# A change to a kernel

A Trainium2 kernel in raw Bass. Each change is traced through the code before it is run; then its result is given, and at the end why.

## The inputs

From the reference program:

~~~python
D_MODEL = 1024
BATCH = 1
SEQ = 256
DEPTH = 2
N_META = 16
GRID_W = 64
NORM_EPS = 1e-6
SC_WIDTH = D_MODEL // 2
SC_KERNEL = 3
GLA_HEADS = 4
GLA_DV = (D_MODEL // 2) // GLA_HEADS
GLA_DK = GLA_DV // 2
GLA_GATE_RANK = 16
GLA_GATE_TAU = 16.0
GLA_CHUNK = 64
MIX_SPLIT_SIZES = [SC_WIDTH] * 3 + [GLA_HEADS * GLA_DK] * 2 + [GLA_HEADS * GLA_DV] * 2 + [GLA_GATE_RANK] * 2
MIX_IN = sum(MIX_SPLIT_SIZES)
ATT_HEAD_DIM = 64
ATT_HEADS = D_MODEL // ATT_HEAD_DIM
ATT_KV_HEADS = 4
ATT_GROUP = ATT_HEADS // ATT_KV_HEADS
ATT_BLOCK = 128
ROPE_THETA = 10000.0
ATT_IN = ATT_HEADS * ATT_HEAD_DIM + 2 * ATT_KV_HEADS * ATT_HEAD_DIM
MOE_GROUPS = 4
MOE_EXPERTS_PER_GROUP = 8
N_EXPERTS = MOE_GROUPS * MOE_EXPERTS_PER_GROUP
MOE_TOP_K = 2
MOE_D_FF = 256
N_EVEN = (DEPTH + 1) // 2
N_ODD = DEPTH // 2
kernel_name = "hybrid_conv_gla_axialgqa_hmoe_encoder"
_drawn_inputs = setup_inputs
def setup_inputs(seed: int = 0) -> dict:
    key = jax.random.key(seed)
    ks = jax.random.split(key, 24)
    nrm = lambda k, shape, scale: jax.random.normal(k, shape, jnp.float32) * scale
    gain = lambda k, shape: 1.0 + 0.02 * jax.random.normal(k, shape, jnp.float32)
    D = D_MODEL
    return {
        "x": nrm(ks[0], (BATCH, SEQ, D), 1.0),
        "meta_tokens": nrm(ks[1], (N_META, D), 1.0),
        "norm_mix": gain(ks[2], (DEPTH, D)),
        "norm_ffn": gain(ks[3], (DEPTH, D)),
        "norm_final": gain(ks[4], (D,)),
        "sc_w_in": nrm(ks[5], (N_EVEN, D, MIX_IN), D ** -0.5),
        "sc_conv_w": nrm(ks[6], (N_EVEN, SC_KERNEL, SC_WIDTH), SC_KERNEL ** -0.5),
        "gla_w_gate_fwd": nrm(ks[7], (N_EVEN, GLA_GATE_RANK, GLA_HEADS * GLA_DK), GLA_GATE_RANK ** -0.5),
        "gla_b_gate_fwd": nrm(ks[8], (N_EVEN, GLA_HEADS * GLA_DK), 0.1),
        "gla_w_gate_bwd": nrm(ks[9], (N_EVEN, GLA_GATE_RANK, GLA_HEADS * GLA_DK), GLA_GATE_RANK ** -0.5),
        "gla_b_gate_bwd": nrm(ks[10], (N_EVEN, GLA_HEADS * GLA_DK), 0.1),
        "gla_norm_w": gain(ks[11], (N_EVEN, GLA_DV)),
        "sc_w_out": nrm(ks[12], (N_EVEN, SC_WIDTH + GLA_HEADS * GLA_DV, D), (SC_WIDTH + GLA_HEADS * GLA_DV) ** -0.5),
        "att_w_in": nrm(ks[13], (N_ODD, D, ATT_IN), D ** -0.5),
        "att_q_norm": gain(ks[14], (N_ODD, ATT_HEAD_DIM)),
        "att_k_norm": gain(ks[15], (N_ODD, ATT_HEAD_DIM)),
        "att_w_out": nrm(ks[16], (N_ODD, ATT_HEADS * ATT_HEAD_DIM, D), (ATT_HEADS * ATT_HEAD_DIM) ** -0.5),
        "moe_w_group": nrm(ks[17], (DEPTH, D, MOE_GROUPS), D ** -0.5),
        "moe_b_group": nrm(ks[18], (DEPTH, MOE_GROUPS), 0.01),
        "moe_w_expert": nrm(ks[19], (DEPTH, D, N_EXPERTS), D ** -0.5),
        "moe_b_expert": nrm(ks[20], (DEPTH, N_EXPERTS), 0.01),
        "moe_w_gate": nrm(ks[21], (DEPTH, N_EXPERTS, D, MOE_D_FF), D ** -0.5),
        "moe_w_up": nrm(ks[22], (DEPTH, N_EXPERTS, D, MOE_D_FF), D ** -0.5),
        "moe_w_down": nrm(ks[23], (DEPTH, N_EXPERTS, MOE_D_FF, D), MOE_D_FF ** -0.5),
    }
def setup_inputs(seed=0):
    import zlib
    import numpy as np
    out = dict(_drawn_inputs(seed))
    spreads = {}
    factors = {'norm_final': 2.876,
     'att_q_norm': 5.905,
     'att_k_norm': 8.0,
     'moe_b_group': 3.386,
     'moe_b_expert': 4.371}
    for name, (base, spread) in spreads.items():
        noise = np.random.default_rng([zlib.crc32(name.encode()), seed]).standard_normal(out[name].shape)
        drawn = base * np.exp(spread * noise) if base else spread * noise
        out[name] = __import__('jax').numpy.asarray(drawn.astype(out[name].dtype))
    for name, factor in factors.items():
        out[name] = (out[name] * factor).astype(out[name].dtype)
    return out
~~~

## The kernel

This version passes the check below. Parts that the changes do not touch are left out, as marked.

~~~python
import concourse.bass as bass
from concourse import mybir
from contextlib import ExitStack
def build_program(nc: bass.Bass, A: dict, out: bass.AP):
    f32 = mybir.dt.float32
    f32r = mybir.dt.float32r
    u32 = mybir.dt.uint32
    i32 = mybir.dt.int32
    ALU = mybir.AluOpType
    ACT = mybir.ActivationFunctionType
    X = mybir.AxisListType.X
    P = 128
    SEQ, D = A["x"].shape[1], A["x"].shape[2]
    NM = A["meta_tokens"].shape[0]
    T = NM + SEQ
    KC = D // P
    TILE_AT = [0, NM, NM + P]
    TILE_N = [NM, P, P]
    HEADS, DV, DK, C = 4, 128, 64, 64
    RANK = A["gla_w_gate_fwd"].shape[1]
    QH, KVH, HD = 16, 4, 64
    G, EPG, F = 4, 8, 256
    EPS = 1e-6
    TAU = 16.0
    W = 512
# ... lines 26 to 42 left out
    AT = {u: j for j, u in enumerate(UNITS)}
# ... lines 44 to 51 left out
        same = [16 * (2 if UNITS[i][0] == "gu" else 1) * (i <= j) for i in range(j % RING, NU, RING)]
# ... lines 53 to 55 left out
    with ctx:
        def sb(name, shape, dt=f32):
            return ctx.enter_context(nc.sbuf_tensor(name, shape, dt))
        made = {}
        def sem(name):
            if name not in made:
                made[name] = ctx.enter_context(nc.semaphore(name))
            return made[name]
# ... lines 64 to 66 left out
        with ExitStack() as plain:
            raw = [plain.enter_context(nc.sbuf_tensor(f"raw{i}", [P, UNIT], f32)) for i in range(RING)]
            hnT = plain.enter_context(nc.sbuf_tensor("hnT", [P, KC, T], f32))
            w_g_in = plain.enter_context(nc.sbuf_tensor("w_g_in", [P, KC, 2 * RANK], f32))
        mix_lo = [sb(f"mix_lo{i}", [P, UNIT], f32r) for i in range(RING)]
        hnT_hi = sb("hnT_hi", [P, KC, T], f32r)
        w_g_lo = sb("w_g_lo", [P, KC, 2 * RANK], f32r)
        consts = sb("consts", [P, A["consts"].shape[1]])
        rope = sb("rope", [P, 2, 3, 32])
        stats = sb("stats", [P, 5, 4, 3])
        w_g_hi = sb("w_g_hi", [P, KC, 2 * RANK], f32r)
        conv_w = sb("conv_w", [P, 3, 4])
        gla_gain = sb("gla_gain", [P, DV])
        qk_gain = sb("qk_gain", [P, 2, HD])
        w_route = [sb(f"w_route{l}", [P, KC, 36]) for l in range(2)]
        b_route = sb("b_route", [P, 2, 36])
        idx_g = sb("idx_g", [P, 3, 8], u32)
        idx_e = sb("idx_e", [P, 3, 8], u32)
        n_iter = sb("n_iter", [P, 3], i32)
        junk = sb("junk", [P, DV])
        att_max = sb("att_max", [P, 32])
# ... lines 88 to 94 stand in the diff
        moe_scratch = sb("moe_scratch", [P, 2250])
        w_hi = [sb(f"w_hi{i}", [P, UNIT], f32r) for i in range(BUFS)]
        w_lo = [sb(f"w_lo{i}", [P, UNIT], f32r) for i in range(BUFS)]
        x_hi = sb("x_hi", [P, KC, P], f32r)
        x_lo = sb("x_lo", [P, KC, P], f32r)
        heT_hi = sb("heT_hi", [P, 2, 2, P], f32r)
        heT_lo = sb("heT_lo", [P, 2, 2, P], f32r)
        ysum_hi = sb("ysum_hi", [P, D], f32r)
        ysum_lo = sb("ysum_lo", [P, D], f32r)
        selT = sb("selT", [P, T], f32r)
        spent = [0]
        area = [scratch]
        def carve(*shape):
            n = 1
            for s in shape:
                n *= s
            ap = area[0][:, spent[0]:spent[0] + n]
            spent[0] += n
            assert spent[0] <= area[0].shape[1], spent[0]
            if len(shape) == 2:
                return ap.rearrange("p (a b) -> p a b", a=shape[0])
            if len(shape) == 3:
                return ap.rearrange("p (a b c) -> p a b c", a=shape[0], b=shape[1])
            return ap
        ident = consts[:, 0:128]
# ... lines 120 to 124 left out
        before = consts[:, 640:768]
        ones = consts[:, 768:896]
        iota = consts[:, 896:1024]
        valid = consts[:, 1024:1027]
        z = carve(4, T + 2)
        conv = carve(4, T)
        gT = carve(1, T)[0:2 * RANK + 1, 0, :]
        wgate = carve(1, W)[0:2 * RANK + 1, 0, :]
        ya = carve(4, T)
        qT = carve(2, T)
        kT = carve(2, T)
        ktok = carve(3, 256)
        la = carve(3, W)
        decay = carve(4, 5)
        E = carve(4, T)
# ... lines 140 to 146 stand in the diff
        yb = kend
        v = hn[:, 0:3, 0:W]
        rs = hn[:, 0:3, W:2 * W]
        spent[0] = 0
        qs = carve(4, QH // 2, HD)
        ks = carve(3, KVH, HD)
        ks2 = carve(3, KVH, 2 * HD)
        vs = carve(3, KVH * HD)
        rot_dve = carve(2, QH // 2, HD)
        rot_pool = carve(2, QH // 2, HD)
        qT1 = carve(8, 2 * P)
        kT1 = carve(KVH, T)
        qsq = carve(2, QH, HD)
        ksq = rot_pool[:, :, :, :].rearrange("p a h d -> p (a h) d")[:, 0:3 * KVH, :]
        probs = carve(4, T)
# ... lines 162 to 184 left out
        B = [ctx.enter_context(nc.psum_tensor(f"bank{i}", [P, W], f32)) for i in range(8)]
        def chain(eng, name):
            n = [0]
            def link(ins):
                n[0] += 1
                ins.then_inc(sem(name), 1)
                eng.wait_ge(sem(name), n[0])
            return link
        block = ctx.enter_context(nc.Block())
        def upto(n):
            return sum(len(t) for t in NORM_TILES[:n])
        def hnT_count(n):
            return sum(len(t) * (1 if i % 2 else 2) for i, t in enumerate(NORM_TILES[:n]))
# ... lines 198 to 218 left out
            kind, count = MIX_READ[l][b]
            eng.wait_ge(sem("proj_ps"), PROJ[kind] + count)
        def scale_heads(link, ops, x, first, gn):
            n = x.shape[1]
            link(ops.tensor_tensor(x, x, hstat[:, 3, first:first + n].unsqueeze(2).to_broadcast([P, n, HD]), ALU.mult))
            link(ops.tensor_tensor(x, x, gn.unsqueeze(1).to_broadcast([P, n, HD]), ALU.mult))
        def rotate(link, ops, x, dst, t, tmp):
            nh = x.shape[1]
            ta, tb = tmp[:, 0, 0:nh, :], tmp[:, 1, 0:nh, :]
            x0, x1 = x[:, :, 0:HD:2], x[:, :, 1:HD:2]
            c = rope[:, 0, t, :].unsqueeze(1).to_broadcast([P, nh, 32])
            s = rope[:, 1, t, :].unsqueeze(1).to_broadcast([P, nh, 32])
            ops.tensor_tensor(ta[:, :, 0:32], x0, c, ALU.mult)
            ops.tensor_tensor(ta[:, :, 32:64], x1, s, ALU.mult)
            ops.tensor_tensor(tb[:, :, 0:32], x0, s, ALU.mult)
# ... lines 234 to 239 stand in the diff
            ops.tensor_tensor(w_lo[j % BUFS][:, :], raw[(MOE_SLOT0[l] + j) % RING][:, :], w_hi[j % BUFS][:, :].bitcast(f32),
                              ALU.subtract).then_inc(sem(f"{name}{l}"), 1)
        @block.sync
        def _(sp):
            sp.dma_start(h[:, 1, :], A["x"][0, 0:P, :]).then_inc(sem("h_in"), 16)
            sp.dma_start(h[:, 2, :], A["x"][0, P:2 * P, :]).then_inc(sem("h_in"), 16)
            sp.dma_start(h[0:NM, 0, :], A["meta_tokens"]).then_inc(sem("h_in"), 16)
            sp.dma_start(consts[:, :], A["consts"]).then_inc(sem("consts_in"), 16)
            sp.dma_start(gain[:, :], A["norm_mix"][0:1, :].broadcast_to([P, D])).then_inc(sem("gain0_in"), 16)
            def mix_block(l, b, half):
                slot = (MIX_SLOT0[l] + 2 * b + half) % RING
                dst = raw[slot][:, :].rearrange("p (c n) -> p c n", c=4)
                w_in, w_out = (A["sc_w_in"], A["sc_w_out"]) if l == 0 else (A["att_w_in"], A["att_w_out"])
                cols = MIX0_COLS if l == 0 else MIX1_COLS
                if b < len(cols):
                    src = w_in[0].rearrange("(p c) n -> p c n", c=KC)[:, :, cols[b]:cols[b] + W]
                else:
                    n = b - len(cols)
                    src = w_out[0].rearrange("(c p) n -> p c n", c=KC)[:, :, n * W:(n + 1) * W]
                sp.dma_start(dst, src[:, 4 * half:4 * half + 4, :]).then_inc(sem(f"mix_w{slot}"), 16)
            def unit(l, g, j):
                kind, e, half = UNITS[j]
                dst = raw[(MOE_SLOT0[l] + j) % RING]
                if kind == "gu":
                    gu = dst[:, :].rearrange("p (u c n) -> p u c n", u=2, c=4)
                    for u, name in enumerate(("moe_w_gate", "moe_w_up")):
                        src = A[name][l].rearrange("(g e) (p c) n -> g e p c n", g=G, c=KC)[bass.ds(g, 1), e, :, 4 * half:4 * half + 4, :]
                        sp.dma_start(gu[:, u], src.rearrange("g p c n -> p (g c) n")).then_inc(sem(f"raw{l}_{j % RING}"), 16)
                else:
                    src = A["moe_w_down"][l].rearrange("(g e) (p c) n -> g e p c n", g=G, c=2)[bass.ds(g, 1), e]
                    sp.dma_start(dst[:, :].rearrange("p (c n) -> p c n", c=2), src.rearrange("g p c n -> p (g c) n"))\
# ... lines 271 to 315 left out
        def _(pool):
# ... lines 317 to 326 left out
            pool.dma_start(gla_gain[:, :], A["gla_norm_w"].broadcast_to([P, DV])).then_inc(sem("gla_params_in"), 16)
# ... lines 328 to 330 left out
            for u in range(0, 2 * NMIX[0], 2):
                if u == 2 * NMIX[0] - 4:
                    pool.wait_ge(sem("feat_hi"), 1)
                    nc.gpsimd.tensor_tensor(hnT_lo[:, 0:4, :], ya[:, :, :], hnT_hi[:, 0:4, :].bitcast(f32), ALU.subtract).then_inc(sem("pool_step"), 1)
# ... lines 335 to 345 left out
            for n in range(1, 5):
                src = [None, A["norm_ffn"][0:1, :], A["norm_mix"][1:2, :], A["norm_ffn"][1:2, :],
                       A["norm_final"].rearrange("(a n) -> a n", a=1)][n]
                pool.wait_ge(sem("hn_ready"), upto(n))
                pool.dma_start(gain[:, :], src.broadcast_to([P, D])).then_inc(sem("gain_in"), 16)
# ... lines 351 to 379 left out
        def _(act):
            link = chain(act, "act_chain")
            def norm(n, steps=None):
                tiles = NORM_TILES[n]
                act.wait_ge(sem("clear"), 1)
                link(nc.scalar.activation(junk[:, 0:3], stats[:, n, 1, :], ACT.Sqrt))
                for i, t in enumerate(tiles):
                    wait_h(act, n, i, steps)
                    m = TILE_N[t]
                    nc.scalar.activation(hn[0:m, t, :], h[0:m, t, :], ACT.Square,
                                         accum_out=stats[0:m, n, 0, t:t + 1]).then_inc(sem("norm_ss"), 1)
                act.wait_ge(sem("norm_var"), n + 1)
                nc.scalar.activation(stats[:, n, 2, :], stats[:, n, 1, :], ACT.Sqrt).then_inc(sem("norm_std"), 1)
            def transposes_out(n):
                for i, t in enumerate(NORM_TILES[n]):
                    m = TILE_N[t]
                    for half in range(1 if n % 2 else 2):
                        act.wait_ge(sem("hnT_ps"), 2 * (upto(n) + i) + half + 1)
                        dst = hnT if n % 2 else hnT_hi
                        nc.scalar.activation(dst[:, 4 * half:4 * half + 4, TILE_AT[t]:TILE_AT[t] + m],
                                             B[half][:, :].rearrange("p (c n) -> p c n", c=4)[:, :, 0:m], ACT.Copy).then_inc(sem("hnT_act"), 1)
            def round_mix(l, b, half):
# ... lines 402 to 411 left out
                nc.scalar.activation(mix_hi[u % MIX_BUFS][:, :], raw[slots[-1]][:, :], ACT.Copy).then_inc(sem("mix_hi"), 1)
# ... lines 413 to 419 left out
            nc.scalar.activation(gT[0:2 * RANK, :], B[2][0:2 * RANK, 0:T], ACT.Copy).then_inc(sem("g_ev"), 1)
            for m in range(2):
                act.wait_ge(sem("proj_ps"), PROJ["q"] + m + 1)
                nc.scalar.activation(qT[:, m, :], B[3 + m][:, 0:T], ACT.Copy, scale=DK ** -0.5).then_inc(sem("q_ev"), 1)
            round_mix(0, 1, 1)
            round_mix(0, 2, 0)
            for t in range(3):
                n = TILE_N[t]
# ... lines 428 to 435 left out
            for t in range(3):
                n = TILE_N[t]
# ... lines 438 to 440 left out
                nc.scalar.activation(v[0:n, t, :], B[3 + t][0:n, :], ACT.Copy).then_inc(sem("v_ev"), 1)
            round_mix(0, 3, 0)
            for m in range(2):
                act.wait_ge(sem("kT_ps"), m + 1)
                nc.scalar.activation(kT[:, m, :], B[6 + m][:, 0:T], ACT.Copy).then_inc(sem("kT_ev"), 1)
            for t in range(3):
                n = TILE_N[t]
# ... lines 448 to 452 left out
            for m in range(4):
# ... lines 454 to 457 left out
                nc.scalar.activation(z[:, m, 1:T + 1], B[6 + m % 2][:, 0:T], ACT.Copy).then_inc(sem("ax_ev"), 1)
            for dm in range(4):
                act.wait_ge(sem("cum_ps"), dm + 1)
                act.wait_ge(sem("la_ready"), 3)
                nc.scalar.activation(E[:, dm, :], B[dm][:, 0:T], ACT.Exp).then_inc(sem("E_exp"), 1)
                nc.scalar.activation(Ei[:, dm, :], B[dm][:, 0:T], ACT.Exp, scale=-1.0).then_inc(sem("E_exp"), 1)
            for t in range(3):
                n = TILE_N[t]
                act.wait_ge(sem("kend_ps"), t + 1)
                nc.scalar.activation(kend[0:n, t, :], B[[4, 5, 0][t]][0:n, :], ACT.Exp).then_inc(sem("kend_exp"), 1)
            round_mix(0, 5, 0)
            round_mix(0, 5, 1)
            round_mix(0, 6, 0)
            act.wait_ge(sem("proj_ps"), PROJ["ab"] + 4)
            act.wait_ge(sem("ya_ready"), 4)
# ... lines 473 to 491 stand in the diff
                norm(n)
                transposes_out(n)
                round_weights(l, 0, 0)
                act.wait_ge(sem("gl_shift"), l + 1)
                tiles = NORM_TILES[n]
                a, b = tiles[0], tiles[-1] + 1
                nc.scalar.activation(expg[:, a:b, :], expg[:, a:b, :], ACT.Exp).then_inc(sem("gl_exp"), 1)
                round_weights(l, 0, 1)
                x_high(l, 0, 0)
                act.wait_ge(sem("top_diff"), l + 1)
                nc.scalar.activation(rstat[:, 4, a:b], rstat[:, 3, a:b], ACT.Exp).then_inc(sem("top_exp"), 1)
                x_high(l, 0, 1)
                act.wait_ge(sem("n_iter_ready"), l + 1)
                n_it = act.value_load(n_iter[0:1, l:l + 1], min_val=G, max_val=3 * G)
                nadd = 2 * len(tiles)
# ... lines 507 to 534 left out
            def x_high(l, it, half):
                act.wait_ge(sem(f"x_ps{l}"), 2 * it + half + 1)
                nc.scalar.activation(x_hi[:, 4 * half:4 * half + 4, :], B[half][:, :].rearrange("p (c n) -> p c n", c=4),
                                     ACT.Copy).then_inc(sem(f"x_hi{l}"), 1)
            def y_out(l, s, nadd):
                act.wait_ge(sem(f"w_used{l}"), s * NU + BUFS)
                act.wait_ge(sem(f"sc_ps{l}"), PRIMED + s * nadd)
                for half in range(2):
                    nc.scalar.activation(ysum_hi[:, half * W:(half + 1) * W], B[5 + half][:, :], ACT.Copy).then_inc(sem(f"y_hi{l}"), 1)
            def round_weights(l, it, j):
# ... lines 545 to 547 left out
                nc.scalar.activation(w_hi[j % BUFS][:, :], raw[(MOE_SLOT0[l] + j) % RING][:, :], ACT.Copy).then_inc(sem(f"w_hi{l}"), 1)
            def heT_high(l, it, e):
# ... lines 550 to 554 left out
                nc.scalar.activation(heT_hi[:, e % 2, :, :], B[4][:, 0:2 * P].rearrange("p (c n) -> p c n", c=2), ACT.Copy)\
# ... lines 556 to 562 left out
            def head_root(nth, lo, hi):
                act.wait_ge(sem("head_var"), nth)
                nc.scalar.activation(hstat[:, 2, lo:hi], hstat[:, 1, lo:hi], ACT.Sqrt).then_inc(sem("head_std"), 1)
            def q_raw(n, i):
# ... lines 567 to 569 left out
                nc.scalar.activation(qs[:, 2 * n + i], qb, ACT.Copy).then_inc(sem("q_raw"), 1)
            def kv_raw(t):
# ... lines 572 to 574 left out
                nc.scalar.activation(ks[:, t, :, :], kb, ACT.Copy).then_inc(sem("kv_raw"), 1)
                nc.scalar.activation(vs[:, t, :], B[2 + t][:, 256:512], ACT.Copy).then_inc(sem("kv_raw"), 1)
            def qT_out(n):
                for i in range(2):
                    act.wait_ge(sem("qk1T_ps"), KVH + 2 * n + i + 1)
                    nc.scalar.activation(qT1[:, 4 * n:4 * n + 4, i * P:(i + 1) * P],
                                         B[[5, 6, 0, 1][2 * n + i]][:, :].rearrange("p (c n) -> p c n", c=4), ACT.Copy).then_inc(sem("qk1T_ev"), 1)
# ... lines 582 to 595 left out
            for hv in range(KVH):
                act.wait_ge(sem("qk1T_ps"), hv + 1)
                nc.scalar.activation(kT1[:, hv, :], B[[1, 2, 3, 4][hv]][:, 0:T], ACT.Copy).then_inc(sem("qk1T_ev"), 1)
# ... lines 599 to 607 left out
            def pT_out(u):
# ... lines 609 to 611 left out
                nc.scalar.activation(pT[:, u % 2, :, :], B[4 + u % 2][:, :].rearrange("p (c n) -> p c n", c=4), ACT.Copy).then_inc(sem("pT_ev"), 1)
            def oT_high(u):
                _, i, pair = UNIT_OF[u]
                act.wait_ge(sem("oT_ps"), u + 1)
                nc.scalar.activation(hnT_hi[:, pair, i * P:(i + 1) * P], B[7][:, 0:P], ACT.Copy).then_inc(sem("feat_hi"), 1)
# ... lines 617 to 637 left out
        def _(dve):
            link = chain(dve, "dve_chain")
            def norm(n):
                tiles = NORM_TILES[n]
                dve.wait_ge(sem("norm_ss"), upto(n + 1))
                nc.vector.tensor_scalar(stats[:, n, 1, :], stats[:, n, 0, :], 1.0 / D, EPS, ALU.mult, ALU.add).then_inc(sem("norm_var"), 1)
                dve.wait_ge(sem("norm_std"), n + 1)
                link(nc.vector.reciprocal(stats[:, n, 3, :], stats[:, n, 2, :]))
# ... lines 646 to 649 left out
                for t in tiles:
                    m = TILE_N[t]
                    nc.vector.scalar_tensor_tensor(hn[0:m, t, :], h[0:m, t, :], stats[0:m, n, 3, t:t + 1], gain[0:m, :],
                                                   ALU.mult, ALU.mult).then_inc(sem("hn_ready"), 1)
            def transposes_out(n):
                for i, t in enumerate(NORM_TILES[n]):
                    m = TILE_N[t]
                    if n % 2 == 0:
                        for half in range(2):
                            part = slice(4 * half, 4 * half + 4)
                            dve.wait_ge(sem("hnT_act"), hnT_count(n) + 2 * i + half + 1)
                            nc.vector.tensor_tensor(hnT_lo[:, part, TILE_AT[t]:TILE_AT[t] + m],
# ... lines 662 to 667 left out
            nc.vector.memset(stats[:, :, :, :].rearrange("p a b c -> p (a b c)"), 1.0).then_inc(sem("clear"), 1)
# ... lines 669 to 675 left out
            for t in range(3):
                n = TILE_N[t]
# ... lines 678 to 681 left out
            for t in range(3):
                n = TILE_N[t]
# ... lines 684 to 688 left out
            for t in range(3):
                n = TILE_N[t]
# ... lines 691 to 693 left out
                r4 = rs[0:n, t, :].rearrange("p (h d) -> p h d", h=HEADS)
                nc.vector.tensor_tensor(r4, r4, gla_gain[0:n, :].unsqueeze(1).to_broadcast([n, HEADS, DV]), ALU.mult).then_inc(sem("rs_ready"), 1)
            low_mix(dve, nc.vector, 0, 9)
            dve.wait_ge(sem("E_exp"), 8)
            link(nc.vector.tensor_copy(decay[:, 0:2, 0:1], E[:, 0:2, NM - 1:NM]))
            link(nc.vector.tensor_copy(decay[:, 0:2, 1:5], E[:, 0:2, NM + C - 1:T:C]))
            link(nc.vector.tensor_copy(decay[:, 2:4, 0:1], E[:, 2:4, 0:1]))
            link(nc.vector.tensor_copy(decay[:, 2:4, 1:5], E[:, 2:4, NM:T:C]))
            dve.wait_ge(sem("q_ev"), 2)
            dve.wait_ge(sem("kT_ev"), 2)
            for d in range(2):
                nc.vector.tensor_tensor(E[:, 2 * d:2 * d + 2, :], E[:, 2 * d:2 * d + 2, :], qT[:, :, :], ALU.mult).then_inc(sem("qk_dec"), 1)
                nc.vector.tensor_tensor(Ei[:, 2 * d:2 * d + 2, :], Ei[:, 2 * d:2 * d + 2, :], kT[:, :, :], ALU.mult).then_inc(sem("qk_dec"), 1)
            for t in range(3):
                n = TILE_N[t]
# ... lines 709 to 721 left out
            for tap in range(3):
                for m in range(4):
                    src = z[:, m, tap:tap + T]
                    if tap == 0:
                        last = nc.vector.tensor_scalar(conv[:, m, :], src, conv_w[:, 0, m:m + 1], None, ALU.mult)
                    else:
                        last = nc.vector.scalar_tensor_tensor(conv[:, m, :], src, conv_w[:, tap, m:m + 1], conv[:, m, :],
                                                       ALU.mult, ALU.add)
                link(last)
            for m in range(4):
                dve.wait_ge(sem("proj_ps"), PROJ["ab"] + m + 1)
                nc.vector.tensor_tensor(ya[:, m, :], B[6 + m % 2][:, 0:T], conv[:, m, :], ALU.mult).then_inc(sem("ya_ready"), 1)
            for k in range(8):
                d, i = k % 2, k // 2
                j = i if d == 0 else 4 - i
                dve.wait_ge(sem("kvs_ps"), k + 1)
                if i:
                    dve.wait_ge(sem("state"), 4 * (k - 1))
# ... lines 740 to 746 stand in the diff
                        else:
                            nc.vector.scalar_tensor_tensor(new, state[rows, 4 * d + i - 1, m, :], decay[rows, 2 * d + m, j:j + 1], got,
                                                           ALU.mult, ALU.add).then_inc(sem("state"), 1)
# ... lines 750 to 760 stand in the diff
                dve.wait_ge(sem("o_ss"), 4 * i + 4)
                nc.vector.tensor_scalar(oss[0:n, i, 1, :], oss[0:n, i, 0, :], 1.0 / DV, EPS, ALU.mult, ALU.add).then_inc(sem("o_var"), 1)
                dve.wait_ge(sem("o_std"), i + 1)
# ... lines 764 to 786 stand in the diff
                    n = TILE_N[t]
                    k = 3 * half + t
                    if k == 2:
                        low_mix(dve, nc.vector, 0, 15)
                    dve.wait_ge(sem("proj_ps"), PROJ["out0"] + k + 1)
                    hh = h[0:n, t, half * W:(half + 1) * W]
                    nc.vector.tensor_tensor(hh, B[[2, 3, 4, 5, 0, 1][k]][0:n, :], hh, ALU.add).then_inc(sem("h_mixed0"), 1)
            def moe(l):
                n = 1 + 2 * l
                tiles = NORM_TILES[n]
                a, b = tiles[0], tiles[-1] + 1
                NT = b - a
                norm(n)
                transposes_out(n)
                nc.vector.tensor_tensor(selT[:, TILE_AT[a]:T], consts[:, TILE_AT[a]:T], consts[:, TILE_AT[a]:T],
# ... lines 802 to 890 left out
                def add_tokens(s, part):
                    for k in (2 * part, 2 * part + 1):
                        half, t = k // NT, tiles[k % NT]
                        n = TILE_N[t]
                        dve.wait_ge(sem(f"sc_ps{l}"), PRIMED + s * nadd + k + 1)
                        dve.wait_ge(sem(f"h_added{l}"), PRIMED + s * nadd)
                        hh = h[0:n, t, half * W:(half + 1) * W]
                        nc.vector.tensor_tensor(hh, B[k % 2][0:n, :], hh, ALU.add).then_inc(sem(f"h_added{l}"), 1)
# ... lines 899 to 952 left out
            def head_var(sq, first):
                at = slice(first, first + sq.shape[1])
                link(nc.vector.tensor_reduce(hstat[:, 0, at], sq, X, ALU.add))
                nc.vector.tensor_scalar(hstat[:, 1, at], hstat[:, 0, at], 1.0 / HD, EPS, ALU.mult, ALU.add).then_inc(sem("head_var"), 1)
            def head_rstd(sq, first, nth):
                at = slice(first, first + sq.shape[1])
                dve.wait_ge(sem("head_std"), nth)
                nc.vector.reciprocal(hstat[:, 3, at], hstat[:, 2, at]).then_inc(sem("head_rstd"), 1)
# ... lines 961 to 991 left out
            def oT_out(u):
                _, i, pair = UNIT_OF[u]
                dve.wait_ge(sem("feat_hi"), 4 + u + 1)
                nc.vector.tensor_tensor(hnT_lo[:, pair, i * P:(i + 1) * P], B[7][:, 0:P],
# ... lines 996 to 1013 left out
            for half in range(2):
                for i in range(2):
# ... lines 1016 to 1019 left out
                    hh = h[:, 1 + i, half * W:(half + 1) * W]
                    nc.vector.tensor_tensor(hh, B[k][:, :], hh, ALU.add).then_inc(sem("h_mixed1"), 1)
# ... lines 1022 to 1024 left out
        def _(pe):
            mm = nc.tensor.matmul
            def transposes(n):
                for i, t in enumerate(NORM_TILES[n]):
                    m = TILE_N[t]
# ... lines 1030 to 1032 left out
                    for half in range(2):
# ... lines 1034 to 1037 left out
                        for c in range(4):
                            last = nc.tensor.transpose(B[half][:, c * P:c * P + m], hn[0:m, t, 4 * half + c:D:KC], ident[0:m, 0:m])
# ... lines 1040 to 1052 left out
            def split_product(dst, left, right, start, stop):
                mm(dst, left[0], right[0], start=start, stop=False)
                mm(dst, left[1], right[0], start=False, stop=False)
                return mm(dst, left[0], right[1], start=False, stop=stop)
            def features(c, lo, hi):
                return hnT_hi[:, c, lo:hi], hnT_lo[:, c, lo:hi]
# ... lines 1059 to 1071 left out
            def feature_major(w, m, bank, closing=False):
                product(bank[:, 0:T], lambda c: (w(c, m * P, (m + 1) * P), features(c, 0, T)), closing)
            def token_major(w, t, lo, hi, bank, rows=None, closing=False, at=None):
                n = rows or TILE_N[t]
                at = TILE_AT[t] if at is None else at
                product(bank[0:n, 0:hi - lo], lambda c: (features(c, at, at + n), w(c, lo, hi)), closing)
# ... lines 1078 to 1084 left out
            for t in range(3):
                n = TILE_N[t]
                mm(B[t][0:n, :], gT[:, TILE_AT[t]:TILE_AT[t] + n], wgate[:, :], start=True, stop=True).then_inc(sem("la_ps"), 1)
# ... lines 1088 to 1092 left out
            for m in range(2):
                for t in range(3):
                    n = TILE_N[t]
                    last = nc.tensor.transpose(B[6 + m][:, TILE_AT[t]:TILE_AT[t] + n], ktok[0:n, t, m * P:(m + 1) * P], ident[0:n, 0:n])
# ... lines 1097 to 1106 left out
            for dm in range(4):
                if dm == 3:
                    pe.wait_ge(sem("r_ev"), 1)
                for t in range(3):
                    n = TILE_N[t]
                    last = mm(B[dm][:, TILE_AT[t]:TILE_AT[t] + n], la[0:n, t, dm * P:(dm + 1) * P],
                              (incl_fwd, incl_bwd)[dm // 2][0:n, 0:n], start=True, stop=True)
                last.then_inc(sem("cum_ps"), 1)
            for t in range(3):
                n = TILE_N[t]
                bank = B[[4, 5, 0][t]]
                pe.wait_ge(sem("r_ev"), t + 2) if t < 2 else pe.wait_ge(sem("E_exp"), 2)
                mm(bank[0:n, 0:256], strict_bwd[0:n, 0:n], la[0:n, t, 0:256], start=True, stop=True)
                mm(bank[0:n, 256:512], strict_fwd[0:n, 0:n], la[0:n, t, 256:512], start=True, stop=True).then_inc(sem("kend_ps"), 1)
            w = mix_weights(0, 4)
            for m in range(4):
                pe.wait_ge(sem("ax_ev"), m + 3) if m < 2 else pe.wait_ge(sem("z_ready"), m - 1)
                feature_major(w, m, B[6 + m % 2], closing=m == 3)
            w = mix_weights(0, 5)
            for m in range(4):
                pe.wait_ge(sem("z_ready"), m + 3) if m < 2 else pe.wait_ge(sem("ya_ready"), m - 1)
                feature_major(w, m, B[6 + m % 2], closing=m == 3)
# ... lines 1129 to 1171 stand in the diff
                    rows = slice(64 * hh, 64 * hh + 64)
                    for j, (tt, p0, cn) in enumerate(CHUNKS):
                        if tt != t:
                            continue
                        for d, prev in ((0, j - 1), (1, 3 - j)):
                            if 0 <= prev <= 3:
                                last = mm(o[p0:p0 + cn, m * DV:(m + 1) * DV], E[rows, 2 * d + m, at + p0:at + p0 + cn],
                                          state[rows, 4 * d + prev, m, :], start=False, stop=True, skip_group_check=True)
                last.then_inc(sem("o_ps"), 1)
            def yb_transposes(i, t):
# ... lines 1182 to 1196 stand in the diff
            pe.wait_ge(sem("pool_step"), 3)
            for half in range(2):
                w = mix_weights(0, 6 + half)
                for t in range(3):
                    token_major(w, t, 0, W, B[[2, 3, 4, 5, 0, 1][3 * half + t]], closing=t == 2)
            def moe(l):
                n = 1 + 2 * l
                tiles = NORM_TILES[n]
                a, b = tiles[0], tiles[-1] + 1
                NT = b - a
                transposes(n)
                mm(B[5][:, :], ident, consts[:, 0:W], start=True, stop=True)
                mm(B[6][:, :], ident, consts[:, 0:W], start=True, stop=True).then_inc(sem(f"w_used{l}"), BUFS)
                wait_hnT(pe, n)
                pe.wait_ge(sem("route_in"), 128)
                for c in range(KC):
                    last = mm(B[7][0:36, TILE_AT[a]:T], w_route[l][:, c, :], hnT[:, c, TILE_AT[a]:T], start=(c == 0), stop=(c == KC - 1))
                last.then_inc(sem("logitsT_ps"), 1)
                pe.wait_ge(sem("logitsT"), l + 1)
                for t in tiles:
                    last = nc.tensor.transpose(B[6][:, 36 * t:36 * t + 36], logitsT[0:36, TILE_AT[t]:TILE_AT[t] + P], ident[0:36, 0:36])
                last.then_inc(sem("logits_ps"), 1)
                pe.wait_ge(sem("onehot"), l + 1)
                for t in tiles:
                    for s in range(a, t + 1):
                        mm(B[7][:, 4 * t:4 * t + 4], before if s == t else ones, onehot[:, s, :], start=(s == a), stop=(s == t))
                for s in tiles:
                    last = mm(B[7][:, 16:20], ones, onehot[:, s, :], start=(s == a), stop=(s == b - 1))
# ... lines 1225 to 1245 left out
                def he_transposes(it, e):
                    pe.wait_ge(sem(f"he_ready{l}"), PRIMED + it * EPG + e + 1)
                    pe.wait_ge(sem(f"heT{l}"), PRIMED + it * EPG + e)
                    for c in range(2):
                        last = nc.tensor.transpose(B[4][:, c * P:(c + 1) * P], he[:, e % 2, c:F:2], ident)
                    last.then_inc(sem(f"heT_ps{l}"), 1)
                def down(it, e):
# ... lines 1253 to 1257 left out
                    for half in range(2):
                        for c in range(2):
                            at = c * D + half * W
                            last = split_product(B[5 + half][:, :], (heT_hi[:, e % 2, c, :], heT_lo[:, e % 2, c, :]),
                                                 [w[j % BUFS][:, at:at + W] for w in (w_hi, w_lo)],
                                                 e == 0 and c == 0, e == EPG - 1 and c == 1)
                    last.then_inc(sem(f"w_used{l}"), 1)
                def gather(it, half):
                    pe.wait_ge(sem(f"sel{l}"), it + 1)
                    pe.wait_ge(sem(f"h_added{l}"), PRIMED + it * nadd)
                    for c in range(4):
                        for t in tiles:
                            m = TILE_N[t]
                            last = mm(B[half][:, c * P:(c + 1) * P], hn[0:m, t, 4 * half + c:D:KC], sel[0:m, t, :],
                                      start=(t == a), stop=(t == b - 1))
                    last.then_inc(sem(f"x_ps{l}"), 1)
                def gather_gates(it):
                    pe.wait_ge(sem(f"selT{l}"), it + 1)
                    for t in tiles:
                        m = TILE_N[t]
                        last = mm(B[7][:, 0:EPG], sel[0:m, t, :], gates[0:m, t, :], start=(t == a), stop=(t == b - 1))
                    last.then_inc(sem(f"gates_ps{l}"), 1)
                def transpose_selection(it):
                    pe.wait_ge(sem(f"slot_gates{l}"), it + 1)
                    for t in tiles[::-1]:
                        m = TILE_N[t]
                        last = nc.tensor.transpose(B[7][:, 64 + TILE_AT[t]:64 + TILE_AT[t] + m], sel[0:m, t, :], ident[0:m, 0:m])
                    last.then_inc(sem(f"selT_ps{l}"), 1)
                def scatter(s, part):
# ... lines 1287 to 1290 left out
                    for k in (2 * part, 2 * part + 1):
                        half, t = k // NT, tiles[k % NT]
                        m = TILE_N[t]
# ... lines 1294 to 1296 left out
                        mm(B[k % 2][0:m, :], back, ysum_hi[:, half * W:(half + 1) * W], start=True, stop=False)
                        mm(B[k % 2][0:m, :], back, ysum_lo[:, half * W:(half + 1) * W], start=False, stop=True).then_inc(sem(f"sc_ps{l}"), 1)
                pe.sem_inc(sem(f"sc_ps{l}"), PRIMED)
# ... lines 1300 to 1330 left out
            for t in range(3):
                token_major(w, t, 0, W, B[2 + t], rows=P, closing=t == 2)
# ... lines 1333 to 1336 left out
            for hv in range(KVH):
                for t in range(3):
                    m = TILE_N[t]
                    last = nc.tensor.transpose(B[[1, 2, 3, 4][hv]][:, TILE_AT[t]:TILE_AT[t] + m], ks2[0:m, t, hv, :], ident[0:m, 0:m])
                last.then_inc(sem("qk1T_ps"), 1)
            def q_transposes(n):
                for i in range(2):
                    for c in range(4):
                        last = nc.tensor.transpose(B[[5, 6, 0, 1][2 * n + i]][:, c * P:(c + 1) * P],
                                                   qs[:, 2 * n + i, 2 * c:2 * c + 2, :].rearrange("p h d -> p (h d)"), ident)
# ... lines 1347 to 1350 left out
            def att_scores(u):
# ... lines 1352 to 1356 left out
                for o in range(2):
                    rows = slice(64 * o, 64 * o + 64)
                    mm(B[2 * (u % 2) + o][:, 0:T], qT1[rows, pair, i * P:(i + 1) * P], kT1[rows, pair // 2, :],
                       start=True, stop=True).then_inc(sem("s_ps"), 1)
            def att_values(u):
# ... lines 1362 to 1368 left out
                for o in range(2):
                    dst = B[7][64 * o:64 * o + 64, 0:P]
                    mm(dst, vs[:, 1, hv * HD:(hv + 1) * HD], pT[:, u % 2, 2 * o, :], start=True, stop=False)
                    mm(dst, vs[:, 2, hv * HD:(hv + 1) * HD], pT[:, u % 2, 2 * o + 1, :], start=False, stop=False)
                    last = mm(dst, vs[0:NM, 0, hv * HD:(hv + 1) * HD], pTm[0:NM, u % 2, o, :], start=False, stop=True)
# ... lines 1374 to 1377 left out
            for u in range(17):
# ... lines 1379 to 1386 left out
                for o in range(2):
                    for t in (1, 2):
                        last = nc.tensor.transpose(B[4 + u % 2][:, (2 * o + t - 1) * P:(2 * o + t) * P],
                                                   probs[:, 2 * (u % 2) + o, TILE_AT[t]:TILE_AT[t] + P], ident)
                if u:
                    pe.wait_ge(sem("pTm_ev"), u)
                for o in range(2):
                    last = nc.tensor.transpose(B[6][0:NM, o * P:(o + 1) * P], probs[:, 2 * (u % 2) + o, 0:NM], ident)
# ... lines 1395 to 1402 left out
            for half in range(2):
                w = mix_weights(1, 3 + half)
                for i in range(2):
                    token_major(w, 1 + i, 0, W, B[2 * half + i], closing=i == 1, at=i * P)
# ... lines 1407 to 1414 left out
    same = s // 64 == c // 64
# ... lines 1416 to 1442 left out
~~~

## The check

Each version is built for the chip and then run in the instruction-level simulator with its race detector on. The run must end, and the outputs must be finite and agree with the reference within bounds. A version can fail by a data race, a semaphore race, a deadlock, NaN or inf, wrong values, a read of memory that it has not written, or a refusal by the build. The simulator fills memory that was never written with NaN and refuses most reads of bytes that still belong to an earlier tile.

## Change 1, to the kernel above

~~~diff
--- before.py
+++ after.py
@@ -88,7 +88,7 @@
         att_sum = sb("att_sum", [P, 32])
         att_rcp = sb("att_rcp", [P, 32])
         turns = ExitStack()
-        scratch = turns.enter_context(nc.sbuf_tensor("scratch", [P, 15200], f32))
+        scratch = turns.enter_context(nc.sbuf_tensor("scratch", [P, 15600], f32))
         hnT_lo = turns.enter_context(nc.sbuf_tensor("hnT_lo", [P, KC, T], f32r))
         mix_hi = [turns.enter_context(nc.sbuf_tensor(f"mix_hi{i}", [P, UNIT], f32r)) for i in range(MIX_BUFS)]
         turns.close()
@@ -140,7 +140,7 @@
         Ei = carve(4, T)
         kend = carve(3, W)
         state = carve(8, 2, 128)
-        masked = carve(4, 2 * P)
+        masked = carve(2 * HEADS, 2 * P)
         oss = carve(3, 4, 4)
         la_tmp = E[:, :, :].rearrange("p a b -> p (a b)")
         la_tmp2 = Ei[:, :, :].rearrange("p a b -> p (a b)")
@@ -234,6 +234,9 @@
             link(ops.tensor_tensor(tb[:, :, 32:64], x1, c, ALU.mult))
             ops.tensor_tensor(dst[:, :, 0:HD:2], ta[:, :, 0:32], ta[:, :, 32:64], ALU.subtract)
             link(ops.tensor_tensor(dst[:, :, 1:HD:2], tb[:, :, 0:32], tb[:, :, 32:64], ALU.add))
+        def score_place(i, hd):
+            return B[2 + hd][:, 0:2 * P] if i < 2 else B[2 + hd // 2][:, 2 * P * (hd % 2):2 * P * (hd % 2) + 2 * P]
+        OUT_BANK = [6, 0, 4]
         def subtract(eng, ops, l, it, j):
             eng.wait_ge(sem(f"w_hi{l}"), it * NU + j + 1)
             name, _, _ = low_done(j)
@@ -473,19 +476,28 @@
             nc.scalar.activation(hnT_hi[:, 0:4, :], ya[:, :, :], ACT.Copy).then_inc(sem("feat_hi"), 1)
             round_mix(0, 6, 1)
             round_mix(0, 7, 0)
-            for i, t in enumerate((1, 2, 0)):
+            def head_squares(i, t):
                 n = TILE_N[t]
                 act.wait_ge(sem("o_ps"), i + 1)
                 for hd in range(HEADS):
-                    src = B[[6, 0, 6][i] + hd % 2][0:n, (hd // 2) * DV:(hd // 2 + 1) * DV]
+                    src = B[OUT_BANK[i] + hd % 2][0:n, (hd // 2) * DV:(hd // 2 + 1) * DV]
                     nc.scalar.activation(junk[0:n, :], src, ACT.Square,
                                          accum_out=oss[0:n, i, 0, hd:hd + 1]).then_inc(sem("o_ss"), 1)
                     act.wait_ge(sem("o_ss"), 4 * i + hd + 1)
                 act.wait_ge(sem("o_var"), i + 1)
                 nc.scalar.activation(oss[0:n, i, 2, :], oss[0:n, i, 1, :], ACT.Sqrt).then_inc(sem("o_std"), 1)
+            def ybT_high(i, t):
+                n = TILE_N[t]
                 act.wait_ge(sem("ybT_ps"), i + 1)
                 nc.scalar.activation(hnT_hi[:, 4:8, TILE_AT[t]:TILE_AT[t] + n],
-                                     B[[6, 0, 6][i]][:, :].rearrange("p (c n) -> p c n", c=4)[:, :, 0:n], ACT.Copy).then_inc(sem("feat_hi"), 1)
+                                     B[OUT_BANK[i]][:, :].rearrange("p (c n) -> p c n", c=4)[:, :, 0:n], ACT.Copy).then_inc(sem("feat_hi"), 1)
+            link(nc.scalar.activation(junk[:, 0:3], stats[:, 0, 1, :], ACT.Sqrt))
+            head_squares(0, 1)
+            head_squares(1, 2)
+            head_squares(2, 0)
+            ybT_high(0, 1)
+            ybT_high(1, 2)
+            ybT_high(2, 0)
             round_mix(0, 7, 1)
             def moe(l):
                 n = 1 + 2 * l
@@ -740,7 +752,7 @@
                 for m in range(2):
                     for hh in range(2):
                         rows = slice(64 * hh, 64 * hh + 64)
-                        got = B[[1, 2, 3, 4, 5, 0, 1, 2][k]][rows, 256 * m + DV * hh:256 * m + DV * hh + DV]
+                        got = B[[2, 3, 4, 5, 0, 1, 0, 1][k]][rows, 256 * m + DV * hh:256 * m + DV * hh + DV]
                         new = state[rows, 4 * d + i, m, :]
                         if i == 0:
                             nc.vector.tensor_copy(new, got).then_inc(sem("state"), 1)
@@ -750,11 +762,11 @@
             def mask_scores(i, t):
                 n = TILE_N[t]
                 for hd in range(HEADS):
-                    dve.wait_ge(sem("sc_ps"), 4 * i + hd + 1)
-                    if i:
-                        dve.wait_ge(sem("o_ps"), i)
-                    nc.vector.tensor_tensor(masked[0:n, hd, :].rearrange("p (d c) -> p d c", d=2)[:, :, 0:n],
-                                            B[2 + hd][0:n, 0:256].rearrange("p (d c) -> p d c", d=2)[:, :, 0:n],
+                    dve.wait_ge(sem("sc_ps"), 4 * i + hd + 1 if i < 2 else 12)
+                    if i == 2:
+                        dve.wait_ge(sem("o_ps"), 1)
+                    nc.vector.tensor_tensor(masked[0:n, HEADS * (i % 2) + hd, :].rearrange("p (d c) -> p d c", d=2)[:, :, 0:n],
+                                            score_place(i, hd)[0:n, :].rearrange("p (d c) -> p d c", d=2)[:, :, 0:n],
                                             fwd_bwd[0:n, :].rearrange("p (d c) -> p d c", d=2)[:, :, 0:n], ALU.mult).then_inc(sem("masked"), 1)
             def head_norm(i, t):
                 n = TILE_N[t]
@@ -764,23 +776,23 @@
                 link(nc.vector.reciprocal(oss[0:n, i, 3, :], oss[0:n, i, 2, :]))
                 dve.wait_ge(sem("rs_ready"), 3)
                 for hd in range(HEADS):
-                    src = B[[6, 0, 6][i] + hd % 2][0:n, (hd // 2) * DV:(hd // 2 + 1) * DV]
+                    src = B[OUT_BANK[i] + hd % 2][0:n, (hd // 2) * DV:(hd // 2 + 1) * DV]
                     nc.vector.scalar_tensor_tensor(yb[0:n, t, hd * DV:(hd + 1) * DV], src, oss[0:n, i, 3, hd:hd + 1],
                                                    rs[0:n, t, hd * DV:(hd + 1) * DV], ALU.mult, ALU.mult).then_inc(sem("yb_ready"), 1)
             def ybT_low(i, t):
                 n = TILE_N[t]
                 dve.wait_ge(sem("feat_hi"), 1 + i + 1)
                 at = slice(TILE_AT[t], TILE_AT[t] + n)
-                nc.vector.tensor_tensor(hnT_lo[:, 4:8, at], B[[6, 0, 6][i]][:, :].rearrange("p (c n) -> p c n", c=4)[:, :, 0:n],
+                nc.vector.tensor_tensor(hnT_lo[:, 4:8, at], B[OUT_BANK[i]][:, :].rearrange("p (c n) -> p c n", c=4)[:, :, 0:n],
                                         hnT_hi[:, 4:8, at].bitcast(f32), ALU.subtract).then_inc(sem("ybT_ev"), 1)
             mask_scores(0, 1)
+            mask_scores(1, 2)
             head_norm(0, 1)
-            mask_scores(1, 2)
+            mask_scores(2, 0)
+            head_norm(1, 2)
+            head_norm(2, 0)
             ybT_low(0, 1)
-            head_norm(1, 2)
-            mask_scores(2, 0)
             ybT_low(1, 2)
-            head_norm(2, 0)
             ybT_low(2, 0)
             for half in range(2):
                 for t in range(3):
@@ -1129,43 +1141,41 @@
             pe.wait_ge(sem("kend"), 6)
             pe.wait_ge(sem("E_exp"), 8)
             pe.wait_ge(sem("v_ev"), 3)
-            for k in range(8):
+            def chunk_sums(k):
                 d, i = k % 2, k // 2
                 t, p0, n = CHUNKS[i if d == 0 else 4 - i]
                 if k >= 6:
-                    pe.wait_ge(sem("state"), 4 * (k - 5))
-                bank = B[[1, 2, 3, 4, 5, 0, 1, 2][k]]
+                    pe.wait_ge(sem("state"), 4 * (k - 1))
+                bank = B[[2, 3, 4, 5, 0, 1, 0, 1][k]]
                 for m in range(2):
                     last = mm(bank[:, 256 * m:256 * m + 256], kend[p0:p0 + n, t, 256 * d + P * m:256 * d + P * (m + 1)],
                               v[p0:p0 + n, t, 256 * m:256 * m + 256], start=True, stop=True)
                 last.then_inc(sem("kvs_ps"), 1)
-            pe.wait_ge(sem("state"), 32)
-            pe.wait_ge(sem("qk_dec"), 4)
             def scores(i, t):
                 n = TILE_N[t]
                 at = TILE_AT[t]
                 for hd in range(HEADS):
                     m, rows = hd // 2, slice(64 * (hd % 2), 64 * (hd % 2) + 64)
                     if i:
-                        pe.wait_ge(sem("masked"), 4 * (i - 1) + hd + 1)
+                        pe.wait_ge(sem("masked"), hd + 1 if i == 1 else 8)
                     for d in range(2):
-                        last = mm(B[2 + hd][0:n, d * P:d * P + n], Ei[rows, 2 * d + m, at:at + n], E[rows, 2 * d + m, at:at + n], start=True, stop=True)
+                        last = mm(score_place(i, hd)[0:n, d * P:d * P + n], Ei[rows, 2 * d + m, at:at + n], E[rows, 2 * d + m, at:at + n], start=True, stop=True)
                     last.then_inc(sem("sc_ps"), 1)
             def outputs(i, t):
                 n = TILE_N[t]
                 at = TILE_AT[t]
-                base = [6, 0, 6][i]
+                base = OUT_BANK[i]
                 if i == 0:
                     pe.wait_ge(sem("ya_ready"), 4)
-                if i == 2:
-                    pe.wait_ge(sem("ybT_ev"), 1)
                 for hd in range(HEADS):
                     m, hh = hd // 2, hd % 2
                     o = B[base + hh]
                     pe.wait_ge(sem("masked"), 4 * i + hd + 1)
                     for d in range(2):
-                        mm(o[0:n, m * DV:(m + 1) * DV], masked[0:n, hd, d * P:d * P + n], v[0:n, t, hd * DV:(hd + 1) * DV],
+                        mm(o[0:n, m * DV:(m + 1) * DV], masked[0:n, HEADS * (i % 2) + hd, d * P:d * P + n], v[0:n, t, hd * DV:(hd + 1) * DV],
                            start=(m == 0 and d == 0), stop=False, skip_group_check=True)
+                if i == 0:
+                    pe.wait_ge(sem("state"), 32)
                 for hd in range(HEADS):
                     m, hh = hd // 2, hd % 2
                     o = B[base + hh]
@@ -1182,15 +1192,22 @@
                 n = TILE_N[t]
                 pe.wait_ge(sem("yb_ready"), 4 * i + 4)
                 for hd in range(HEADS):
-                    last = nc.tensor.transpose(B[[6, 0, 6][i]][:, hd * P:hd * P + n], yb[0:n, t, hd * P:(hd + 1) * P], ident[0:n, 0:n])
+                    last = nc.tensor.transpose(B[OUT_BANK[i]][:, hd * P:hd * P + n], yb[0:n, t, hd * P:(hd + 1) * P], ident[0:n, 0:n])
                 last.then_inc(sem("ybT_ps"), 1)
+            for k in range(6):
+                chunk_sums(k)
+            pe.wait_ge(sem("state"), 16)
+            pe.wait_ge(sem("qk_dec"), 4)
             scores(0, 1)
+            chunk_sums(6)
+            chunk_sums(7)
+            scores(1, 2)
             outputs(0, 1)
-            scores(1, 2)
+            scores(2, 0)
+            pe.wait_ge(sem("state"), 32)
             outputs(1, 2)
+            outputs(2, 0)
             yb_transposes(0, 1)
-            scores(2, 0)
-            outputs(2, 0)
             yb_transposes(1, 2)
             yb_transposes(2, 0)
             pe.wait_ge(sem("ybT_ev"), 3)
~~~

### Trace

1. The diff, in order.
 - `scratch` grows from 15200 to 15600 floats.
 - `masked` doubles to `carve(2 * HEADS, 2 * P)`.
 - New `score_place` and `OUT_BANK = [6, 0, 4]`.
 - ACT: the loop is split into `head_squares` and `ybT_high`, preceded by a linked Sqrt of `stats[:, 0, 1, :]` into `junk[:, 0:3]`.
 - DVE: state sums read banks [2,3,4,5,0,1,0,1]. `mask_scores` has new waits and slots. All three head norms now precede the `ybT_low` calls.
 - PE: `chunk_sums` has a new wait, and scores, outputs and transposes are reordered. The `ybT_ev >= 1` wait is gone, and the `state >= 32` wait has moved.

2. Carve sum with T = 272: z 1096, conv 1088, gT 272, wgate 512, ya 1088, qT 544, kT 544, ktok 768, la 1536, decay 20, E 1088, Ei 1088, kend 1536, state 2048, masked 2048, oss 48. The total is 15324, within 15600, so the assert in `carve` holds. The attention carve restarts at 0 and keeps its size. Per partition the growth is 1600 bytes. `RING`, `BUFS` and `MIX_BUFS` are left out, so the SBUF total cannot be formed. The region is also shared with `moe_scratch`, `w_hi` and the rest after `turns.close()`, so the growth costs space only if the mixing side is the larger.

3. The shift moves `hnT_lo` and `mix_hi` by 1600 bytes under the expert buffers. Could expert writes reach bytes still read by layer 0's mixing? ACT's `round_weights(l, 0, 0)` comes after `transposes_out(n)`, which waits `hnT_ps`, hence `hn_ready`, which DVE raises after all the `h_mixed0` adds. Those follow every out0 product, so layer 0 closes at any offset. For layer 1 the `round_mix(1, ...)` calls are in left-out lines; no printed line shows a conflict.

4. `chunk_sums` 0..5 write banks 2,3,4,5,0,1. Earlier users are the cumulative sums in B[0..3], closed by `E_exp >= 8`, and the kend products in 4, 5, 0, whose readers feed `kend >= 6`, waited just above. k = 6 goes to bank 0, last used by k = 4. The wait is `state >= 4 * 5 = 20`; each k adds 4 in DVE order, so 20 means k = 0..4 are read. k = 7 waits 24, so k = 5's bank 1 is read. DVE's bank list matches PE's.

5. `scores(0, 1)` runs after `state >= 16`, meaning k = 0..3 are out of banks 2..5, exactly the four it writes. `qk_dec >= 4` guards E and Ei. Can the state loop starve? DVE needs `kvs_ps` 7 and 8 for k = 6, 7; PE issues those after `scores(0, 1)`, which waits on nothing from masking. DVE's state 16 needs only kvs 4. No cycle.

6. `scores(1, 2)`, head hd, writes B[2+hd] after `masked >= hd + 1`, so DVE has finished that bank. DVE then waits `sc_ps >= 5..8` per head; PE is writing a different bank by then.
 `scores(2, 0)` packs two heads per bank: hd 0, 1 in B[2] at 0 and 256, hd 2, 3 in B[3]. It waits `masked >= 8`, so banks 2..5 are drained. Does `start=True` on hd 1 spoil hd 0? The Trainium skill's PSUM page says `first_mm` clears bits and not data, and every one of these products is a single matmul, so hd 0's values stay. DVE waits `sc_ps >= 12` before reading either bank, so PE has finished both. No collision arises from the packing.

7. `masked` slots: i = 0 uses 0..3, i = 1 uses 4..7, i = 2 uses 0..3 again. The i = 2 rewrite waits `o_ps >= 1`, raised by the last matmul of `outputs(0, 1)`. The TensorE page says matmuls complete in program order, so all reads of 0..3 are done. `outputs` reads `HEADS * (i % 2) + hd` after `masked >= 4 * i + hd + 1`: counts 1..4, 5..8, 9..12, matching DVE's order.

8. Output banks. i = 0: banks 6, 7, with `ya_ready >= 4`, so the last projection reads are past. i = 1: banks 0, 1, whose last readers are state sums 6 and 7; `state >= 32` precedes it, and inside `outputs(0, 1)` the same wait precedes the first read of `state`. i = 2: banks 4, 5, read last by `mask_scores(1, 2)` at counts 7 and 8; the first matmul waits `masked >= 9`. The removed `ybT_ev` wait protected bank 6 for reuse by i = 2, which has left that bank. In each bank one `start` comes at m == 0, d == 0, and the m == 1 columns are overwritten on clear bits, then added to.

9. Cross-engine order. DVE: mask 0, mask 1, norm 0, mask 2, norm 1, norm 2, low 0, 1, 2. PE: scores 0, sums 6 and 7, scores 1, outputs 0, scores 2, outputs 1, outputs 2, transposes 0..2. ACT: squares 0, 1, 2, then high 0, 1, 2.
 Norm 0 needs `o_ss >= 4`, from squares 0, from `o_ps` 1, from masks 0 and state 32: available. Squares 0 waits `o_var` 1, which norm 0 raises before it waits `o_std`. Mask 2 needs `sc_ps` 12, and scores 2 needs only masked 8. Squares 1 needs `o_ps` 2, needing masked 8; squares 2 needs masked 12, issued before norm 1. Transposes need `yb_ready` 4, 8, 12, none waiting on `ybT_ev`. No deadlock.

10. Transposes overwrite banks 6, 0, 4 after `yb_ready`, which DVE raises after reading them; ACT's squares finished before `o_ss`, which DVE waited on. `feat_hi` is 1 from ya, then 2, 3, 4; `ybT_low(i)` waits i + 2. ACT may read bank 0 while DVE reads bank 6: separate banks. `yb` aliases `kend`, whose last reader is sum 7, before state 32. `hnT_hi[:, 4:8]` is rewritten after all earlier projections.

11. The added Sqrt reads `stats[:, 0, 1, :]`, memset to 1.0 and written by `norm(0)` on DVE; ACT already waited `norm_var >= 1` in its own `norm(0)`. It writes `junk`, whose next writer on ACT comes after `link` waits, and each Square is waited on. The chain count increments with the call, so later links stay matched.

12. The out0 products use 2,3,4,5,0,1 after `ybT_ev >= 3`. By then DVE has finished mask 2 (banks 2, 3), bank 5 was read by squares and norm 2, and bank 4 by low 2. Closed.

13. The riskiest new access is the rewrite of banks 4 and 5 by `outputs(2, 0)`, closed by `pe.wait_ge(sem("masked"), 4 * i + hd + 1)`. The remaining doubt is the unformed space total and the shifted sharing with layer 1 in unseen lines. The forecast is that the version passes.

Verdict before the run: it passes the check (chance of passing: 88 in 100).

### Result

The version failed with a data race.

~~~text
PsumBankConflict: PSUM bank conflict (core 0): PE WRITE(bank2) and the earlier PE WRITE(bank2) both use PSUM bank 2, partitions 0-31, and nothing orders them: the earlier instruction is PE instruction #685 and engine PE is only synchronized with PE instructions through #659. PSUM collision: two Tensor Engine matmuls from different row tiles (stationary operands at SBUF partitions 0 and 64, tiling mode 64x32) write the same PSUM bank quadrant (partitions 0-15 and 0-15) without ordering. The PE array runs different row tiles of one tiling mode concurrently; on trn2 this is NRT error 1004 (PSUM_COLLISION) at 4 or more fp32 columns per matmul and silently wrong sums at 1-2 columns.
Prior Instruction I-4523 :  PE Matmult out=[dt.float32@bank2_set+128:[[512, 16], [1, 16]]] in=[dt.float32@scratch_set+8012:[[15600, 64], [1, 16]], dt.float32@scratch_set+9100:[[15600, 64], [1, 16]]] start_tensor_calc=True stop_tensor_calc=True tile_size=(64, 32) tile_position=(0, 0)  update:S[sc_ps]++1
Current Instruction I-4525 :  PE Matmult wait:S[masked]>=8 out=[dt.float32@bank2_set+256:[[512, 16], [1, 16]]] in=[dt.float32@scratch_set+1005868:[[15600, 64], [1, 16]], dt.float32@scratch_set+1006956:[[15600, 64], [1, 16]]] start_tensor_calc=True stop_tensor_calc=True tile_size=(64, 32) tile_position=(64, 0) 
~~~

## Trying a fix

Two TensorE writes collide in bank 2 during `scores(2, 0)`. The earlier one, at column 128 and tile position (0, 0), is head 0 with `d` = 1. The current one, at column 256 and tile position (64, 0), is head 1 with `d` = 0. `rows` is chosen by `hd % 2`, but the new `score_place` chooses the bank by `hd // 2`, so each bank receives row tiles 0 and 64. `masked >= 8` only proves scores 1 finished; it orders nothing inside scores 2. Heads 2 and 3 repeat this in bank 3. Step 6 considered bits and readers, not row tiles. Left unordered, each row tile here needs its own bank. Swapping the two selectors gives bank 2 heads 0 and 2, and bank 3 heads 1 and 3; PE and DVE share the helper, and no wait is needed.

~~~diff
--- before.py
+++ after.py
@@ -236,5 +236,5 @@
             link(ops.tensor_tensor(dst[:, :, 1:HD:2], tb[:, :, 0:32], tb[:, :, 32:64], ALU.add))
         def score_place(i, hd):
-            return B[2 + hd][:, 0:2 * P] if i < 2 else B[2 + hd // 2][:, 2 * P * (hd % 2):2 * P * (hd % 2) + 2 * P]
+            return B[2 + hd][:, 0:2 * P] if i < 2 else B[2 + hd % 2][:, 2 * P * (hd // 2):2 * P * (hd // 2) + 2 * P]
         OUT_BANK = [6, 0, 4]
         def subtract(eng, ops, l, it, j):
~~~

Every scores 2 product in bank 2 now uses rows 0 to 63, and every one in bank 3 uses rows 64 to 127. The four 256-column places stay disjoint, DVE still waits for `sc_ps >= 12`, and both banks were drained at `masked >= 8`. No count or space changes. The output products already keep each `hh` in its own bank. The main risk is a later fault in the shifted buffers or left-out lines, which this stop hid. Chance of passing: 88 in 100.

The patched version passed the check.

The run confirms that `hd % 2` as bank selector removes the reported conflict and that the check meets no later fault, in the shifted buffers or elsewhere; the patched version was not run on a chip. It cures the fault: head 0 meets only head 2, and head 1 only head 3, without a new wait. Nothing is given up, since heads still share two banks. The printed lines show no other place to mend.

## Why change 1 failed

The deciding rule stands on the Trainium skill's PSUM page and in the message: different row tiles of one tiling mode may not write one bank × quadrant at the same time, and software has to order them. Before the change `B[2 + hd]` gave each head a bank of its own, so the scores wrote no bank from two row tiles. A chip would be harmed: the page records error 1004 for such a pair at 4 or more columns, and these have 16.

The trace in hindsight. Step 6 went wrong. It asked "Does `start=True` on hd 1 spoil hd 0?", answered it through `first_mm`, and closed with "No collision arises from the packing", having considered only PE against DVE. It never asked whether two PE writes into one bank may overlap, which the `rows` line in `scores`, set beside `hd // 2` in `score_place`, would have shown.

Step 7 relies on matmuls completing in program order, which is enough for its reads of `masked`; that does not license two row tiles in one bank. Step 8 left the state products of `outputs` unexamined for row tiles: there `o = B[base + hh]` and `rows` both follow `hd % 2`, so each bank keeps one row half among them.

Step 13 named banks 4 and 5 as the riskiest access, although the packing of step 6 was the new sharing of a bank by heads. Its other doubts, the space total and the shifted buffers, brought no failure when the patched version ran.

To carry over. When a change packs several matmul outputs into one PSUM bank, list the start partition of each one's stationary operand: products from different row tiles of one tiling mode, such as contraction 64 at partitions 0 and 64, must not write the same bank quadrant unordered.
